# Two-block network mixing attention, RWKV, HGRN and feed-forward layers over 256 tokens

A Trainium2 kernel in Tile, and a series of changes to it. Each change is traced through the code, then its result is given.

The kernel keeps the residual of 256 tokens by 1024 features in `self.x` and runs `first_block`, then two rounds of `mixer_layer` and `ffn_layer`. Most weights arrive through `unit`, which loads a `raw` tile, rounds it to a float32r `hi` on the Scalar engine and forms the remainder `lo` on the Vector engine, so that `mm3` builds each product from three matmuls. Activations are normalised by rows, transposed into `hi` and `lo` pairs by `to_T`, and projected into PSUM tiles of one bank each from the `mm` pool; the `mx` pool, also of one-bank tiles, serves transposes and the mixers' other products. The RWKV mixer handles two chunks of 128 tokens: it builds masked products `ab` and `ak`, inverts triangular matrices level by level in `X` and `Y`, and carries a state `st` from the first chunk to the second. Tiles come from pools with a fixed number of slots per tag, and the semaphores between engines are generated from the reads and writes of each tile.

## The inputs

The reference program's inputs, by name, type and shape:

~~~text
x: float32 [1, 256, 1024]
c: float32 [1, 1024]
ada_w: float32 [2, 1024, 3072]
ada_b: float32 [2, 3072]
norm_g: float32 [2, 1024]
ab_w_in: float32 [1, 1024, 4096]
ab_w_out: float32 [1, 1024, 1024]
diff_lq1: float32 [1, 64]
diff_lk1: float32 [1, 64]
diff_lq2: float32 [1, 64]
diff_lk2: float32 [1, 64]
diff_subln_g: float32 [1, 128]
c_w_in: float32 [1, 1024, 2560]
c_w_out: float32 [1, 1024, 1024]
c_sink: float32 [1, 16]
final_g: float32 [1024]
norm1_g_2: float32 [2, 1024]
w_in_2: float32 [2, 1024, 7680]
rwkv_mu_2: float32 [2, 1024]
rwkv_w0_2: float32 [2, 256]
rwkv_w2_2: float32 [2, 64, 256]
rwkv_a0_2: float32 [2, 256]
rwkv_a2_2: float32 [2, 64, 256]
rwkv_g2_2: float32 [2, 128, 256]
rwkv_k_k_2: float32 [2, 256]
rwkv_k_a_2: float32 [2, 256]
rwkv_r_k_2: float32 [2, 4, 64]
rwkv_gn_w_2: float32 [2, 256]
rwkv_gn_b_2: float32 [2, 256]
rwkv_v0_2: float32 [1, 256]
rwkv_v1_2: float32 [1, 256, 32]
rwkv_v2_2: float32 [1, 32, 256]
hgrn_lb_logits_2: float32 [2, 256]
hgrn_gn_g_2: float32 [2, 256]
w_branch_2: float32 [2, 4, 256, 1024]
w_out_2: float32 [2, 1024, 1024]
norm2_g_2: float32 [2, 1024]
w_ffn_gate_2: float32 [2, 1024, 2816]
w_ffn_up_2: float32 [2, 1024, 2816]
w_ffn_down_2: float32 [2, 2816, 1024]
final_g_2: float32 [1024]
~~~

## The kernel

This version passes the check below. Parts that the changes do not touch are left out, as marked.

~~~python
import math
from contextlib import ExitStack
import numpy as np
import concourse.bass as bass
import concourse.tile as tile
from concourse import mybir
from concourse._compat import with_exitstack
F32 = mybir.dt.float32
F32R = mybir.dt.float32r
U8 = mybir.dt.uint8
AF = mybir.ActivationFunctionType
OP = mybir.AluOpType
AX = mybir.AxisListType
PSUM = bass.MemoryType.PSUM
S = 256
D = 1024
DEPTH = 2
EPS = 1e-6
BIG = 1e30
KAPPA = math.exp(-0.5)
A_PATTERNS = ((128, 1), (512, 4), (2048, 16))
DFF = 2816
ROWS = [("norm_g", 2 * D), ("final_g", D), ("norm1_g_2", 2 * D), ("norm2_g_2", 2 * D), ("final_g_2", D),
# ... lines 24 to 26 left out
ROW_OFF = {}
# ... lines 28 to 31 left out
N_ROWS = _o
COLS = [("c", 8), ("rwkv_mu_2", 16), ("rwkv_w0_2", 4), ("rwkv_a0_2", 4), ("rwkv_k_k_2", 4), ("rwkv_k_a_2", 4),
        ("rwkv_r_k_2", 4), ("rwkv_v0_2", 2), ("hgrn_lb_logits_2", 4)]
COL_OFF = {}
# ... lines 36 to 39 left out
N_COLS = _o
def shape_constants():
    i = np.arange(S)
    dist = np.abs(i[:, None] - i[None, :])
    def to_tiles(b):
        return b.reshape(2, 128, S).transpose(1, 0, 2).reshape(128, 2 * S)
    cnt = np.zeros((S, S))
    for window, dil in A_PATTERNS:
        cnt += ((dist % dil) == 0) & (dist // dil <= window // (2 * dil))
    bias = []
    for h in range(8):
        sl = 2.0 ** (-8.0 * (h + 1) / 8)
        bias.append(np.where(cnt > 0, sl * dist - np.log(np.maximum(cnt, 1)), BIG))
    for h in range(4):
        bias.append(2.0 ** (-8.0 * (h + 1) / 4) * dist)
    for h in range(16):
        bias.append(np.where(dist <= 128, 2.0 ** (-8.0 * (h + 1) / 16) * dist, BIG))
    bias = np.stack([to_tiles(b) for b in bias]).astype(np.float32)
    j = np.arange(128)
    ident = np.eye(128)
    strict = (j[:, None] < j[None, :]) * 1.0
    incl = (j[:, None] <= j[None, :]) * 1.0
    lower = (j[None, :] < j[:, None]) * 1.0
    causal = np.where(j[None, :] <= j[:, None], 0.0, BIG)
    halves = (j[:, None] // 64 == j[None, :] // 64) * 1.0
    inv = 500000.0 ** (-np.arange(0, 16, 2, dtype=np.float32) / np.float32(16))
    ang = np.arange(S, dtype=np.float32)[:, None] * inv.astype(np.float32)[None, :]
    ang = np.concatenate([ang, ang], 1).reshape(2, 128, 16).transpose(1, 0, 2).reshape(128, 32)
    cos, sin = np.cos(ang), np.sin(ang)
    cst = np.concatenate([ident, strict, incl, lower, np.zeros((128, 128)), causal, halves, cos, sin,
                          np.ones((128, 1))], 1)
    up = []
    for lv in range(7):
        b = 2 ** lv
        up.append((j[:, None] // (2 * b) == j[None, :] // (2 * b)) & (j[:, None] // b % 2 == 0)
                  & (j[None, :] // b % 2 == 1))
    up = np.stack(up, 1)
    lo = up.transpose(2, 1, 0)
    msk = np.concatenate([up, lo], 1).astype(np.uint8).reshape(128, 14 * 128)
    return bias, cst.astype(np.float32), msk
C_ID, C_STRICT, C_INCL, C_LOWER, C_ZC, C_HALVES, C_COS, C_SIN, C_ONE = 0, 128, 256, 384, 512, 768, 896, 928, 960
N_CST = 961
class Net:
    def __init__(self, ctx, tc, a):
        self.tc, self.nc, self.a = tc, tc.nc, a
        p = lambda name, bufs, **k: ctx.enter_context(tc.tile_pool(name=name, bufs=bufs, **k))
        self.p_const = p("const", 1)
        self.p_raw = p("raw", 4)
        self.p_hi = p("whi", 4)
        self.p_lo = p("wlo", 4)
        self.p_act = p("act", 2)
        self.p_s2 = p("s2", 34)
        self.p_g = p("gat", 6)
        self.p_big = p("big", 6)
        self.p_col = p("colp", 24)
        self.p_mm = p("mm", 4, space=PSUM)
        self.p_mx = p("mx", 4, space=PSUM)
        self.load_consts()
    def s2(self, name="s2", dt=F32):
        t = self.p_s2.tile([128, 512], dt, name=name, tag="s2")
        return t
    def g2(self, name="g2", dt=F32):
        t = self.p_g.tile([128, 512], dt, name=name, tag="g2")
        return t
    def big(self, name):
        t = self.p_big.tile([128, D], F32, name=name, tag="big")
        return t
    def col(self, n=1, name="col"):
        t = self.p_col.tile([128, 32], F32, name=name, tag="col")
        return t[:, :n]
    def mm(self, name="mm"):
        t = self.p_mm.tile([128, 512], F32, name=name, tag="mm")
        return t
    def mx(self, name="mx"):
        t = self.p_mx.tile([128, 512], F32, name=name, tag="mx")
        return t
    def pair(self, name):
        hi = self.p_act.tile([128, 8, S], F32R, name=name + "h", tag="acth")
        lo = self.p_act.tile([128, 8, S], F32R, name=name + "l", tag="actl")
        return hi, lo
    def row_bc(self, out, name, off, n):
        r = self.a["rows"]
        src = bass.AP(tensor=r.tensor, offset=r.offset + ROW_OFF[name] + off, ap=[[0, 128], [1, n]])
        self.nc.gpsimd.dma_start(out, src)
    def load_consts(self):
        nc, a = self.nc, self.a
        cp = self.p_const
        self.cols = cp.tile([128, N_COLS], F32, name="cols")
        nc.scalar.dma_start(self.cols, a["cols"])
        self.x = cp.tile([128, 2, D], F32, name="xres")
        for t in range(2):
            nc.scalar.dma_start(self.x[:, t, :], a["x"][0, t * 128:(t + 1) * 128, :])
        self.cst = cp.tile([128, N_CST], F32, name="cst")
        nc.scalar.dma_start(self.cst, a["cst"])
        self.msk = cp.tile([128, 14, 128], U8, name="msk")
        nc.scalar.dma_start(self.msk, a["msk"].rearrange("p (l j) -> p l j", l=14))
        self.ident = self.cst[:, C_ID:C_ID + 128]
        self.mhalf = cp.tile([128, 32], F32, name="mhalf")
        nc.gpsimd.memset(self.mhalf, -0.5)
    def ccol(self, name, i=0, n=1):
        o = COL_OFF[name] + i
        return self.cols[:, o:o + n]
    def unit(self, src, shape):
        nc = self.nc
        raw = self.p_raw.tile([128, 1024], F32, name="wr", tag="raw")
        hi = self.p_hi.tile([128, 1024], F32R, name="wh", tag="hi")
        lo = self.p_lo.tile([128, 1024], F32R, name="wl", tag="lo")
        v = (lambda t: t) if len(shape) == 1 else v2
        nc.sync.dma_start(v(raw), src)
        nc.scalar.copy(hi, raw)
        nc.vector.tensor_sub(lo, raw, hi.bitcast(F32))
        return v(hi), v(lo)
    def block(self, w, c0, nk=8):
        out = []
        n = w.shape[-1]
        for k in range(0, nk, 2):
            o = w.offset + k * 128 * n + c0
            h, l = self.unit(bass.AP(tensor=w.tensor, offset=o, ap=[[n, 128], [128 * n, 2], [1, 512]]), (2, 512))
            for j in range(2):
                out.append((h[:, j], l[:, j]))
        return out
    def mm3(self, out, ah, al, bh, bl, start, stop):
        mm = self.nc.tensor.matmul
        mm(out, lhsT=ah, rhs=bh, start=start, stop=False)
        mm(out, lhsT=ah, rhs=bl, start=False, stop=False)
        mm(out, lhsT=al, rhs=bh, start=False, stop=stop)
    def proj_tok(self, act, wb, done):
        hi, lo = act
        for t in range(2):
            ps = self.mm()
            for k in range(8):
                self.mm3(ps, hi[:, k, t * 128:(t + 1) * 128], lo[:, k, t * 128:(t + 1) * 128],
                         wb[k][0], wb[k][1], k == 0, k == 7)
            done(t, ps)
    def proj_fm(self, act, wb, done):
        hi, lo = act
        for i in range(2):
            ps = self.mm()
            for j in range(2):
                c = (2 * i + j) * 128
                for k in range(8):
                    self.mm3(ps[:, j * 256:(j + 1) * 256], wb[k][0][:, c:c + 128], wb[k][1][:, c:c + 128],
                             hi[:, k, :], lo[:, k, :], k == 0, k == 7)
            done(i, ps)
    def out_proj(self, act, w, done, nk=8):
        hi, lo = act
        wb = []
        for k in range(nk):
            n = w.shape[-1]
            wb.append(self.unit(bass.AP(tensor=w.tensor, offset=w.offset + k * 128 * n, ap=[[n, 128], [1, 1024]]),
                                (1024,)))
        for t in range(2):
            pss = [self.mm(), self.mm()]
            for k in range(nk):
                for j in range(2):
                    self.mm3(pss[j], hi[:, k, t * 128:(t + 1) * 128], lo[:, k, t * 128:(t + 1) * 128],
                             wb[k][0][:, j * 512:(j + 1) * 512], wb[k][1][:, j * 512:(j + 1) * 512],
                             k == 0, k == nk - 1)
            for j in range(2):
                done(t, j, pss[j])
    def to_T(self, src, t, act, c0, n):
        nc = self.nc
        hi, lo = act
        for g in range(0, n, 4):
            m = min(4, n - g)
            ps = self.mx("tr")
            for j in range(m):
                nc.tensor.transpose(ps[:, j * 128:(j + 1) * 128], src[:, (g + j) * 128:(g + j + 1) * 128], self.ident)
            h = hi[:, c0 + g:c0 + g + m, t * 128:(t + 1) * 128]
            l = lo[:, c0 + g:c0 + g + m, t * 128:(t + 1) * 128]
            pv = ps[:, :m * 128].rearrange("p (a b) -> p a b", a=m)
            nc.scalar.copy(h, pv)
            nc.vector.tensor_sub(l, pv, h.bitcast(F32))
    def rstd(self, ss, n, eps, m=1):
        nc = self.nc
        v = self.col(m, "var")
        nc.vector.tensor_scalar(v, ss, 1.0 / n, eps, op0=OP.mult, op1=OP.add)
        r = self.col(m, "rstd")
        nc.gpsimd.tensor_tensor(r, v, self.mhalf[:, :m], op=OP.pow)
        return r
    def norm_rows(self, t, g, out):
        nc = self.nc
        ss = self.col(1, "ss")
        nc.scalar.activation(out, self.x[:, t, :], AF.Square, accum_out=ss)
        r = self.rstd(ss, D, EPS)
        nc.vector.scalar_tensor_tensor(out, self.x[:, t, :], r, g, op0=OP.mult, op1=OP.mult)
    def softmax(self, ps, qT, kT, bias, p, init=3.0e38):
        nc = self.nc
        nc.tensor.matmul(ps, lhsT=qT, rhs=kT, start=True, stop=True)
        nm = self.col(1, "nm")
        nc.vector.tensor_tensor_reduce(out=p, in0=ps, in1=bias, scale=1.0, scalar=init, op0=OP.add, op1=OP.min,
                                       accum_out=nm)
        l = self.col(1, "l")
        nc.scalar.activation(p, p, AF.Exp, bias=nm, scale=-1.0, accum_out=l)
        return l, nm
    def transpose_p(self, p, dst, evict):
        nc = self.nc
        ps = self.mx("pt")
        for kc in range(2):
            for t in range(2):
                nc.tensor.transpose(ps[:, kc * 256 + t * 128:kc * 256 + t * 128 + 128],
                                    p[:, t, kc * 128:kc * 128 + 128], self.ident)
        evict(dst, ps)
    def dma_bias(self, i):
        b = self.s2("bias")
        self.nc.scalar.dma_start(b, self.a["bias"][i])
        return b.rearrange("p (t k) -> p t k", t=2)
def v2(t):
    return t.rearrange("p (a b) -> p a b", a=2)
def v4(t):
    return t.rearrange("p (a b) -> p a b", a=4)
def bc(ap, shape):
    return ap.to_broadcast(shape)
def load_mod(n, l):
# ... lines 254 to 257 left out
    for part, half in [(1, 0), (0, 0), (1, 1), (0, 1), (2, 0), (2, 1)]:
        ps = n.mx("mod")
        for k in range(0, 8, 2):
            raw = n.p_raw.tile([128, 1024], F32, name="aw", tag="raw")
# ... lines 262 to 278 left out
def ada_norm(n, G, shift):
    nc = n.nc
    act = n.pair("h")
    for t in range(2):
        xn = n.big("xn")
        n.norm_rows(t, G, xn)
        nc.vector.tensor_add(xn, xn, shift)
        n.to_T(xn, t, act, 0, 8)
    return act
def silu2(n, ps, out):
    th = n.g2("th")
    n.nc.scalar.activation(th, ps, AF.Tanh, scale=0.5)
    n.nc.vector.scalar_tensor_tensor(out, th, 1.0, ps, op0=OP.add, op1=OP.mult)
def gated_out(n, act, w, gate):
    nc = n.nc
    def done(t, j, ps):
        s = slice(j * 512, j * 512 + 512)
        tmp = n.g2("go")
        nc.vector.tensor_mul(tmp, ps, gate[:, s])
        nc.vector.tensor_add(n.x[:, t, s], n.x[:, t, s], tmp)
    n.out_proj(act, w, done)
# ... lines 300 to 305 left out
    def fm_done(name, scale):
        def done(i, ps):
            t = n.s2(name)
            if scale is None:
                nc.scalar.copy(t, ps)
            else:
                nc.scalar.activation(t, ps, AF.Copy, scale=scale)
            fm[name, i] = v2(t)
        return done
    tok = {}
    def tok_done(name):
        def done(t, ps):
            o = n.s2(name)
            nc.scalar.copy(o, ps)
            tok[name, t] = o
        return done
# ... lines 322 to 325 left out
    def sg_done(half):
        def done(t, ps):
            o = n.g2("sg")
            silu2(n, ps, o)
            sg[half, t] = o
        return done
# ... lines 332 to 429 left out
    def q_done(blk):
        def done(i, ps):
            t = n.s2("q")
            nc.scalar.activation(t, ps, AF.Copy, scale=-0.125)
            fm["q", blk * 2 + i] = v2(t)
        return done
# ... lines 436 to 460 left out
    def sg_done(half):
        def done(t, ps):
            o = n.g2("sg")
            silu2(n, ps, o)
            sg[half, t] = o
        return done
# ... lines 467 to 511 left out
def first_block(n, upto=None):
# ... lines 513 to 518 left out
    n.csB = n.p_const.tile([128, 8, 128], F32, name="csB")
# ... lines 520 to 532 left out
def plain_norm(n, name, off):
    act = n.pair("h")
    g = n.big("ng")
    n.row_bc(g, name, off, D)
    for t in range(2):
        xn = n.big("xn")
        n.norm_rows(t, g, xn)
        n.to_T(xn, t, act, 0, 8)
    return act
def pv_causal(n, h, pT, v, c0, pv):
    mm = n.nc.tensor.matmul
    o0, o1 = pv[:, h * 64:h * 64 + 64], pv[:, 256 + h * 64:256 + h * 64 + 64]
    mm(o0, lhsT=pT[:, 0:128], rhs=v[0][:, c0:c0 + 64], start=True, stop=True)
    mm(o1, lhsT=pT[:, 128:256], rhs=v[0][:, c0:c0 + 64], start=True, stop=False)
    mm(o1, lhsT=pT[:, 256:384], rhs=v[1][:, c0:c0 + 64], start=False, stop=True)
def stick_breaking(n, q, k, v, vo, yT, c0):
    nc = n.nc
    lower = n.cst[:, C_LOWER:C_LOWER + 128]
    zero = n.cst[:, C_ZC:C_ZC + 1]
    pv = n.mx("pv")
    att = {}
    def weights(t, heads):
        W = 128 * (t + 1)
        m = len(heads)
        z = n.mx("z")
        for i, h in enumerate(heads):
            b0 = (h % 2) * 64
            nc.tensor.matmul(z[:, i * W:(i + 1) * W], lhsT=q[b0:b0 + 64, h // 2, t * 128:t * 128 + 128],
                             rhs=k[b0:b0 + 64, h // 2, 0:W], start=True, stop=True)
        b = n.s2("beta")
        nc.scalar.activation(b[:, :m * W], z[:, :m * W], AF.Sigmoid)
        bv = b[:, :m * W].rearrange("p (h w) -> p h w", h=m)
        d = bv[:, :, W - 128:]
        nc.vector.tensor_tensor(d, d, bc(lower.unsqueeze(1), [128, m, 128]), op=OP.mult)
        kp = n.s2("keep")
        kv = kp[:, :m * W].rearrange("p (h w) -> p h w", h=m)
        nc.vector.tensor_scalar(kp[:, :m * W], b[:, :m * W], -1.0, 1.0, op0=OP.mult, op1=OP.add)
        e = n.s2("between")
        ev = e[:, :m * W].rearrange("p (h w) -> p h w", h=m)
        nc.gpsimd.memset(ev[:, :, W - 1:W], 1.0)
        for i in range(m):
            nc.vector.tensor_tensor_scan(out=ev[:, i, 0:W - 1][:, ::-1], data0=kv[:, i, 1:W][:, ::-1],
                                         data1=bc(zero, [128, W - 1]), initial=1.0, op0=OP.mult, op1=OP.add)
        nc.vector.tensor_mul(b[:, :m * W], b[:, :m * W], e[:, :m * W])
        for i, h in enumerate(heads):
            att[t, h] = bv[:, i, :]
    for t in range(2):
        weights(t, (0, 2))
        weights(t, (1, 3))
    for h in range(4):
        ps = n.mx("pt")
        nc.tensor.transpose(ps[:, 0:128], att[0, h], n.ident)
        nc.tensor.transpose(ps[:, 128:256], att[1, h][:, 0:128], n.ident)
        nc.tensor.transpose(ps[:, 256:384], att[1, h][:, 128:256], n.ident)
        pT = n.s2("pT")
        nc.scalar.copy(pT[:, :384], ps[:, :384])
        pv_causal(n, h, pT, v, vo + h * 64, pv)
    y = n.s2("ysb")
    nc.scalar.copy(y, pv)
    for t in range(2):
        n.to_T(y[:, t * 256:t * 256 + 256], t, yT, c0, 2)
# ... lines 594 to 614 left out
def moba(n, q, k, v, vo, yT, c0):
# ... lines 616 to 618 left out
    for h in range(4):
# ... lines 620 to 622 left out
        for t in range(2):
            W = 128 * (t + 1)
# ... lines 625 to 651 left out
    def scores(ps, par, o, tk, tq):
        for p in range(2):
            nc.tensor.matmul(ps[:, o + p * 128:o + p * 128 + 128],
                             lhsT=key[par * 64:par * 64 + 64, p, tk * 128:tk * 128 + 128],
                             rhs=q[par * 64:par * 64 + 64, p, tq * 128:tq * 128 + 128], start=True, stop=True)
    def level():
        res = []
        for par in range(2):
            ps = n.mx("hs")
            for t in range(2):
                scores(ps, par, t * 256, t, t)
            res.append(ps)
        return res
# ... lines 665 to 707 left out
class Rwkv:
    def __init__(self, n, l):
        self.n, self.l = n, l
        nc, a = n.nc, n.a
        self.wa = n.s2("wa2")
        nc.gpsimd.dma_start(self.wa[:, 0:256], a["wa2"][l])
        nc.gpsimd.dma_start(self.wa[:, 256:512], a["rwkv_g2_2"][l])
        self.om = n.col(8, "ommu")
        mu = n.ccol("rwkv_mu_2", l * 8, 8)
        nc.vector.tensor_scalar(self.om, mu, -1.0, 1.0, op0=OP.mult, op1=OP.add)
        self.x = {}
    def shift(self, i, ps):
        n, nc = self.n, self.n.nc
        xt = n.s2("shift")
        xv = v2(xt)
        pv = v2(ps)
        mu = n.ccol("rwkv_mu_2", self.l * 8, 8)
        for j in range(2):
            c = 2 * i + j
            nc.scalar.activation(xv[:, j, :], pv[:, j, :], AF.Copy, scale=self.om[:, c:c + 1])
            nc.vector.scalar_tensor_tensor(xv[:, j, 1:], pv[:, j, 0:255], mu[:, c:c + 1], xv[:, j, 1:],
                                           op0=OP.mult, op1=OP.add)
        self.x[i] = xv
    def run(self, yT, c0):
        n, nc, l = self.n, self.n.nc, self.l
        mm = nc.tensor.matmul
        col = lambda name, p: n.ccol(name, l * 2 + p, 1)
        r, k, v, wag = (self.x[i] for i in range(4))
        flat = lambda t: t.rearrange("p a b -> p (a b)")
        gl, wa = wag[:, 1, :], wag[:, 0, :]
        lw = v2(n.s2("lw"))
# ... lines 739 to 741 left out
        for p in range(2):
            s = slice(p * 256, p * 256 + 256)
            c = slice(p * 128, p * 128 + 128)
            mm(pw[:, s], lhsT=self.wa[0:64, c], rhs=lw[0:64, 0, :], start=True, stop=True)
            mm(pa[:, s], lhsT=self.wa[64:128, c], rhs=wa[64:128, :], start=True, stop=True)
        sgm, av = v2(n.s2("sgm")), v2(n.s2("av"))
        for p in range(2):
            s = slice(p * 256, p * 256 + 256)
            nc.scalar.activation(sgm[:, p, :], pw[:, s], AF.Sigmoid, bias=col("rwkv_w0_2", p))
            nc.scalar.activation(av[:, p, :], pa[:, s], AF.Sigmoid, bias=col("rwkv_a0_2", p))
        pg = n.mx("pg")
        for t in range(2):
            mm(pg[:, t * 256:t * 256 + 256], lhsT=lw[:, 1, t * 128:t * 128 + 128], rhs=self.wa[:, 256:512],
               start=True, stop=True)
        g = n.s2("rg")
        nc.scalar.copy(g, pg)
        if l == 0:
            nc.vector.tensor_copy(n.v_first, v)
        else:
            v12 = n.s2("v12")
            nc.gpsimd.dma_start(v12[:, 0:64].rearrange("p (c j) -> p c j", c=2),
                                n.a["rwkv_v1_2"][0].rearrange("(c p) j -> p c j", p=128))
            nc.gpsimd.dma_start(v12[0:32, 64:320], n.a["rwkv_v2_2"][0])
            pvl = n.mx("pvl")
            for p in range(2):
# ... lines 767 to 771 left out
            for p in range(2):
                s = slice(p * 256, p * 256 + 256)
                mm(pvm[:, s], lhsT=v12[0:32, 64 + p * 128:64 + p * 128 + 128], rhs=vl[0:32, 0:256],
                   start=True, stop=True)
                nc.scalar.activation(vm[:, s], pvm[:, s], AF.Sigmoid, bias=n.ccol("rwkv_v0_2", p, 1))
            dv = n.s2("dv")
            nc.vector.tensor_sub(dv, flat(n.v_first), flat(v))
            nc.vector.tensor_mul(dv, dv, vm)
            nc.vector.tensor_add(flat(v), flat(v), dv)
        pvt = n.mx("pvt")
        for t in range(2):
            for p in range(2):
                o = t * 256 + p * 128
                nc.tensor.transpose(pvt[:, o:o + 128], v[:, p, t * 128:t * 128 + 128], n.ident)
        vt = n.s2("vt")
        nc.scalar.copy(vt, pvt)
        kk = v2(n.s2("kk"))
        for p in range(2):
            nc.vector.tensor_scalar(kk[:, p, :], k[:, p, :], col("rwkv_k_k_2", p), None, op0=OP.mult)
        sq = n.s2("kksq")
        nc.scalar.activation(sq, flat(kk), AF.Square)
        pn = n.mx("pn")
        mm(pn, lhsT=n.cst[:, C_HALVES:C_HALVES + 128], rhs=sq, start=True, stop=True)
        rn = n.s2("rn")
        nc.vector.tensor_scalar(rn, pn, 1e-24, None, op0=OP.max)
        nc.gpsimd.tensor_tensor(rn, rn, bc(n.mhalf[:, 0:1], [128, 512]), op=OP.pow)
        nc.vector.tensor_mul(flat(kk), flat(kk), rn)
        ka = n.s2("ka")
        for p in range(2):
            omka = n.col(1, "omka")
            nc.vector.tensor_scalar(omka, col("rwkv_k_a_2", p), -1.0, 1.0, op0=OP.mult, op1=OP.add)
            nc.vector.tensor_scalar(ka[:, p * 256:p * 256 + 256], av[:, p, :], col("rwkv_k_a_2", p), omka,
                                    op0=OP.mult, op1=OP.add)
        nc.vector.tensor_mul(flat(k), flat(k), ka)
        bn = v2(n.s2("bn"))
        for p in range(2):
            nc.vector.scalar_tensor_tensor(bn[:, p, :], r[:, p, :], col("rwkv_r_k_2", p), k[:, p, :],
                                           op0=OP.mult, op1=OP.mult)
        pb = n.mx("pb")
        for t in range(2):
            for p in range(2):
                mm(pb[:, t * 4 + p * 2:t * 4 + p * 2 + 2], lhsT=bn[:, p, t * 128:t * 128 + 128],
                   rhs=n.cst[:, C_HALVES:C_HALVES + 128:64], start=True, stop=True)
        bon = n.col(8, "bon")
        nc.vector.tensor_copy(bon, pb[:, 0:8])
        cs = v2(n.s2("cs"))
        one = n.cst[:, C_ONE:C_ONE + 1]
        for p in range(2):
            for c in range(2):
                s = slice(c * 128, c * 128 + 128)
                nc.vector.tensor_tensor_scan(out=cs[:, p, s], data0=bc(one, [128, 128]), data1=sgm[:, p, s],
                                             initial=0.0, op0=OP.mult, op1=OP.add)
        csx = v2(n.s2("csx"))
        nc.vector.tensor_sub(flat(csx), flat(cs), flat(sgm))
        cb = n.col(12, "cb")
        for p in range(2):
            nc.vector.tensor_scalar(cb[:, p * 2:p * 2 + 2], cs[:, p, 127:256:128], KAPPA * 0.5, None, op0=OP.mult)
# ... lines 829 to 842 left out
        for c in range(2):
            s = slice(c * 128, c * 128 + 128)
            nc.vector.scalar_tensor_tensor(arv[c][:, :, 0, :], kk[:, :, s], -1.0, csx[:, :, s],
                                           op0=OP.mult, op1=OP.mult)
            nc.vector.tensor_tensor(arv[c][:, :, 1, :], r[:, :, s], cs[:, :, s], op=OP.mult)
        nc.vector.tensor_mul(flat(kk), flat(kk), flat(av))
        nc.vector.tensor_mul(flat(kk), flat(kk), flat(pinv))
        nc.vector.tensor_mul(flat(k), flat(k), flat(pinv))
        bt, kt = kk, k
        pbk = n.mx("pbk")
        for p in range(2):
            nc.tensor.transpose(pbk[:, p * 128:p * 128 + 128], bt[:, p, 0:128], n.ident)
            nc.tensor.transpose(pbk[:, 256 + p * 128:384 + p * 128], kt[:, p, 0:128], n.ident)
        bk = n.s2("bk")
        nc.scalar.copy(bk, pbk)
        mask = n.cst[:, C_STRICT:C_STRICT + 256]
        ab, ak = {}, {}
        X, Y = {}, {}
        for c in range(2):
            for store, src, nm in ((ab, bt, "ab"), (ak, kt, "ak")):
                for hh in range(2):
                    b0 = hh * 64
                    ps = n.mx("cm")
                    for p in range(2):
                        mm(ps[:, p * 256:p * 256 + 256], lhsT=src[b0:b0 + 64, p, c * 128:c * 128 + 128],
                           rhs=ar[c][b0:b0 + 64, p * 256:p * 256 + 256], start=True, stop=True)
                    t = n.s2(nm)
                    nc.vector.tensor_tensor(v2(t), v2(ps), bc(mask.unsqueeze(1), [128, 2, 256]), op=OP.mult)
                    store[c, hh] = t
            X[c], Y[c] = n.s2("X"), n.s2("Y")
            nc.gpsimd.tensor_copy(v4(Y[c]), bc(n.ident.unsqueeze(1), [128, 4, 128]))
            for hh in range(2):
                nc.vector.copy_predicated(v4(Y[c])[:, hh:4:2, :], bc(n.msk[:, 0, :].unsqueeze(1), [128, 2, 128]),
                                          v2(ab[c, hh])[:, :, 0:128])
            px = n.mx("px")
            for h in range(4):
                nc.tensor.transpose(px[:, h * 128:h * 128 + 128], Y[c][:, h * 128:h * 128 + 128], n.ident)
            nc.scalar.copy(X[c], px)
        hd = lambda h: slice(h * 128, h * 128 + 128)
        aT = lambda c, h: ab[c, h % 2][:, (h // 2) * 256:(h // 2) * 256 + 128]
        bT = lambda c, h: ab[c, h % 2][:, (h // 2) * 256 + 128:(h // 2) * 256 + 256]
        aTk = lambda c, h: ak[c, h % 2][:, (h // 2) * 256:(h // 2) * 256 + 128]
        bTk = lambda c, h: ak[c, h % 2][:, (h // 2) * 256 + 128:(h // 2) * 256 + 256]
        for lv in range(1, 7):
            for c in range(2):
                p1 = n.mx("p1")
                for h in range(4):
                    mm(p1[:, hd(h)], lhsT=aT(c, h), rhs=X[c][:, hd(h)], start=True, stop=True)
                t1 = n.s2("t1")
                nc.scalar.copy(t1, p1)
                if lv < 6:
                    p2 = n.mx("p2")
                    for h in range(4):
                        mm(p2[:, hd(h)], lhsT=Y[c][:, hd(h)], rhs=t1[:, hd(h)], start=True, stop=True)
                p3 = n.mx("p3")
                for h in range(4):
                    mm(p3[:, hd(h)], lhsT=t1[:, hd(h)], rhs=Y[c][:, hd(h)], start=True, stop=True)
                if lv < 6:
                    nc.vector.copy_predicated(v4(X[c]), bc(n.msk[:, 7 + lv, :].unsqueeze(1), [128, 4, 128]), v4(p2))
                nc.vector.copy_predicated(v4(Y[c]), bc(n.msk[:, lv, :].unsqueeze(1), [128, 4, 128]), v4(p3))
        y = n.s2("yr")
        st = None
        for c in range(2):
            pr_ = [n.mx("pr"), n.mx("pr")]
            for h in (0, 2, 1, 3):
                b0, p = (h % 2) * 64, h // 2
                o = pr_[h % 2][:, p * 64:p * 64 + 64]
                vh = vt[:, c * 256 + h * 64:c * 256 + h * 64 + 64]
                mm(o, lhsT=aTk(c, h), rhs=vh, start=True, stop=(c == 0))
                if c:
                    mm(o, lhsT=ar[c][b0:b0 + 64, p * 256:p * 256 + 128], rhs=st[b0:b0 + 64, p * 64:p * 64 + 64],
                       start=False, stop=True)
            R = n.s2("R")
            rv = R[:, 0:256].rearrange("p (h d) -> p h d", h=4)
            for hh in range(2):
                nc.scalar.copy(rv[:, hh:4:2, :], v2(pr_[hh][:, 0:128]))
            pu = n.mx("pu")
            for h in range(4):
                mm(pu[:, h * 64:h * 64 + 64], lhsT=Y[c][:, hd(h)], rhs=R[:, h * 64:h * 64 + 64], start=True, stop=True)
            nc.scalar.copy(R[:, 256:512], pu[:, 0:256])
            if c == 0:
                pst = n.mx("pst")
                for h in range(4):
                    b0, p = (h % 2) * 64, h // 2
                    o = pst[b0:b0 + 64, p * 64:p * 64 + 64]
                    mm(o, lhsT=bk[:, h * 64:h * 64 + 64], rhs=R[:, 256 + h * 64:320 + h * 64], start=True, stop=False)
                    mm(o, lhsT=bk[:, 256 + h * 64:320 + h * 64], rhs=vt[:, h * 64:h * 64 + 64], start=False, stop=True)
                st = n.s2("st")
                for p in range(2):
# ... lines 932 to 934 left out
            for h in (0, 2, 1, 3):
                b0, p = (h % 2) * 64, h // 2
                o = py[h % 2][:, p * 64:p * 64 + 64]
                mm(o, lhsT=bT(c, h), rhs=R[:, 256 + h * 64:320 + h * 64], start=True, stop=False)
                mm(o, lhsT=bTk(c, h), rhs=vt[:, c * 256 + h * 64:c * 256 + h * 64 + 64], start=False, stop=(c == 0))
                if c:
                    mm(o, lhsT=ar[c][b0:b0 + 64, p * 256 + 128:p * 256 + 256], rhs=st[b0:b0 + 64, p * 64:p * 64 + 64],
                       start=False, stop=True)
            yv = y[:, c * 256:c * 256 + 256].rearrange("p (h d) -> p h d", h=4)
            for hh in range(2):
                nc.scalar.copy(yv[:, hh:4:2, :], v2(py[hh][:, 0:128]))
        g8 = lambda t: t.rearrange("p (a b) -> p a b", a=8)
        b8 = lambda t: bc(t.unsqueeze(2), [128, 8, 64])
        mean = n.col(8, "mean")
        nc.vector.tensor_reduce(mean, g8(y), axis=AX.X, op=OP.add)
        nc.vector.tensor_scalar(mean, mean, 1.0 / 64, None, op0=OP.mult)
        nc.vector.tensor_tensor(g8(y), g8(y), b8(mean), op=OP.subtract)
        sq = n.s2("ysq")
        nc.scalar.activation(sq, y, AF.Square)
        var = n.col(8, "var")
        nc.vector.tensor_reduce(var, g8(sq), axis=AX.X, op=OP.add)
        rs = n.rstd(var, 64, 64e-5, 8)
        gn = n.s2("gn")
        n.row_bc(gn[:, 0:256], "rwkv_gn_w_2", l * 256, 256)
        n.row_bc(gn[:, 256:512], "rwkv_gn_b_2", l * 256, 256)
        bw = bc(gn[:, 0:256].unsqueeze(1), [128, 2, 256])
        bb = bc(gn[:, 256:512].unsqueeze(1), [128, 2, 256])
        nc.vector.tensor_tensor(g8(y), g8(y), b8(rs), op=OP.mult)
        nc.vector.tensor_tensor(v2(y), v2(y), bw, op=OP.mult)
# ... lines 964 to 969 left out
def second_consts(n):
    nc = n.nc
    cp = n.p_const
    n.v_first = cp.tile([128, 2, S], F32, name="vfirst")
    t = cp.tile([128, 24], F32, name="lbt")
    lg = n.ccol("hgrn_lb_logits_2", 0, 4)
    m = t[:, 0:2]
    nc.vector.tensor_tensor(m, lg[:, 0:2], lg[:, 2:4], op=OP.max)
    nc.vector.tensor_sub(t[:, 2:4], lg[:, 0:2], m)
    nc.vector.tensor_sub(t[:, 4:6], lg[:, 2:4], m)
# ... lines 980 to 990 left out
def mixer_layer(n, l):
    nc, a = n.nc, n.a
    w = a["w_in_2"][l]
    act = plain_norm(n, "norm1_g_2", l * D)
    yT = n.pair("yT")
    qm, km = v2(n.s2("qm")), v2(n.s2("km"))
    n.proj_tok(act, n.block(w, 0), lambda t, ps: rope_T(n, t, ps, qm, km))
    vs = {}
    def v_done(t, ps):
        vs[t] = n.s2("vs")
        nc.scalar.copy(vs[t], ps)
    n.proj_tok(act, n.block(w, 512), v_done)
    rw = Rwkv(n, l)
    n.proj_fm(act, n.block(w, 1024), lambda i, ps: rw.shift(i, ps))
    n.proj_fm(act, n.block(w, 1536), lambda i, ps: rw.shift(2 + i, ps))
    rw.run(yT, 2)
    sb = {}
    def sb_done(i, ps):
        sb[i] = n.s2("sbqk")
        nc.scalar.activation(sb[i], ps, AF.Copy, scale=(1.0 if i else 0.125))
    n.proj_fm(act, n.block(w, 2048), sb_done)
    stick_breaking(n, v2(sb[0]), v2(sb[1]), vs, 0, yT, 0)
    hq = {}
    def h_done(i, ps):
        hq[i] = n.s2("hqf")
        nc.scalar.activation(hq[i], ps, AF.Sigmoid if i else AF.Copy)
    n.proj_fm(act, n.block(w, 2560), h_done)
    it, sg = n.s2("hi"), n.s2("hg")
    gg = n.s2("hgg")
    n.row_bc(gg[:, 0:256], "hgrn_gn_g_2", l * 256, 256)
    nc.vector.tensor_scalar(gg[:, 0:256], gg[:, 0:256], 0.5, None, op0=OP.mult)
    def ig_done(t, ps):
        s = slice(t * 256, t * 256 + 256)
        nc.scalar.copy(it[:, s], ps[:, 0:256])
        th = n.g2("th")[:, :256]
        nc.scalar.activation(th, ps[:, 256:512], AF.Tanh, scale=0.5)
        nc.vector.scalar_tensor_tensor(sg[:, s], th, 1.0, ps[:, 256:512], op0=OP.add, op1=OP.mult)
        nc.vector.tensor_mul(sg[:, s], sg[:, s], gg[:, 0:256])
    n.proj_tok(act, n.block(w, 3072), ig_done)
    hgrn(n, l, v2(hq[0]), v2(hq[1]), v2(it), sg, yT, 6)
    moba(n, qm, km, vs, 256, yT, 4)
    merged = [n.big("merged") for _ in range(2)]
    for b, br in enumerate((0, 2, 3, 1)):
        th = {}
        def g_done(half):
            def done(t, ps):
                th[half, t] = n.g2("gate")
                nc.scalar.activation(th[half, t], ps, AF.Tanh, scale=0.5)
            return done
        for half in range(2):
            n.proj_tok(act, n.block(w, 3584 + br * D + half * 512), g_done(half))
        wb = a["w_branch_2"][l, br]
        units = [n.unit(bass.AP(tensor=wb.tensor, offset=wb.offset + k * 128 * D, ap=[[D, 128], [1, D]]), (D,))
                 for k in range(2)]
        hi, lo = yT
        for t in range(2):
            for half in range(2):
                s = slice(half * 512, half * 512 + 512)
                ps = n.mm()
                for k in range(2):
                    n.mm3(ps, hi[:, 2 * br + k, t * 128:t * 128 + 128], lo[:, 2 * br + k, t * 128:t * 128 + 128],
                          units[k][0][:, s], units[k][1][:, s], k == 0, k == 1)
                if b == 0:
# ... lines 1054 to 1060 left out
    def done(t, j, ps):
        s = slice(j * 512, j * 512 + 512)
        nc.vector.scalar_tensor_tensor(n.x[:, t, s], ps, 0.5, n.x[:, t, s], op0=OP.mult, op1=OP.add)
    n.out_proj(mT, a["w_out_2"][l], done)
def ffn_layer(n, l):
    nc, a = n.nc, n.a
    act = plain_norm(n, "norm2_g_2", l * D)
    w = a["gu"][l]
    ff = {}
    def ff_tile(b):
        if b % 2:
            t = n.p_big.tile([128, 1024], F32R, name="ffb", tag="big")
            return t[:, 0:512], t[:, 512:1024]
        return n.s2("ffh", F32R), n.s2("ffl", F32R)
    def g_done(b):
        def done(t, ps):
            sl = n.g2("sil")
            nc.scalar.activation(sl[:, 0:256], ps[:, 0:256], AF.Silu)
            nc.vector.tensor_mul(sl[:, 0:256], sl[:, 0:256], ps[:, 256:512])
            n.to_T(sl[:, 0:256], t, (v2(ff[b][0]), v2(ff[b][1])), 0, 2)
        return done
    for b in range(11):
        ff[b] = ff_tile(b)
        n.proj_tok(act, n.block(w, b * 512), g_done(b))
    wd = a["w_ffn_down_2"][l]
    ps = {(t, j): n.mm() for t in range(2) for j in range(2)}
    NK, TAIL = 22, 3
    def step(k, u, t):
        hi, lo = ff[k // 2]
        s = slice((k % 2) * 256 + t * 128, (k % 2) * 256 + t * 128 + 128)
        for j in range(2):
            o = slice(j * 512, j * 512 + 512)
            n.mm3(ps[t, j], hi[:, s], lo[:, s], u[0][:, o], u[1][:, o], k == 0, k == NK - 1)
    us = {}
    for k in range(NK):
        us[k] = n.unit(bass.AP(tensor=wd.tensor, offset=wd.offset + k * 128 * D, ap=[[D, 128], [1, D]]), (D,))
        if k < NK - TAIL:
            for t in range(2):
                step(k, us[k], t)
    for t in range(2):
        for k in range(NK - TAIL, NK):
            step(k, us[k], t)
        for j in range(2):
            s = slice(j * 512, j * 512 + 512)
            nc.vector.tensor_add(n.x[:, t, s], n.x[:, t, s], ps[t, j])
@with_exitstack
def tile_two_blocks(ctx: ExitStack, tc: tile.TileContext, a, out, upto=None):
    n = Net(ctx, tc, a)
    first_block(n, upto)
    if upto is None or upto.startswith("2"):
        second_consts(n)
        for l in range(DEPTH):
            mixer_layer(n, l)
            ffn_layer(n, l)
            if upto == "2l0":
                break
        else:
            g = n.big("fg")
            n.row_bc(g, "final_g_2", 0, D)
            for t in range(2):
                xn = n.big("xn")
                n.norm_rows(t, g, xn)
                tc.nc.sync.dma_start(out[0, t * 128:(t + 1) * 128, :], xn)
            return
    for t in range(2):
        tc.nc.sync.dma_start(out[0, t * 128:(t + 1) * 128, :], n.x[:, t, :])
_PASS = ["x", "ada_w", "ab_w_in", "ab_w_out", "c_w_in", "c_w_out", "w_branch_2", "w_out_2",
         "w_ffn_down_2", "rwkv_g2_2", "rwkv_v1_2", "rwkv_v2_2"]
W_IN_ORDER = [(1792, 2304), (512, 768), (2304, 2560), (768, 1792), (0, 512), (2560, 3584), (3584, 7680)]
def lay_out(inputs):
    f = {k: np.ascontiguousarray(v) for k, v in inputs.items()}
    arrays = {k: f[k] for k in _PASS}
    arrays["rows"] = np.concatenate([f[k].reshape(-1) for k, _ in ROWS])[None]
    arrays["cols"] = np.ascontiguousarray(np.concatenate([f[k].reshape(-1, 128) for k, _ in COLS]).T)
    arrays["w_in_2"] = np.concatenate([f["w_in_2"][:, :, a:b] for a, b in W_IN_ORDER], axis=2)
    arrays["wa2"] = np.concatenate([f["rwkv_w2_2"], f["rwkv_a2_2"]], axis=1)
    arrays["gu"] = np.stack([f["w_ffn_gate_2"].reshape(DEPTH, D, 11, 256), f["w_ffn_up_2"].reshape(DEPTH, D, 11, 256)],
                            axis=3).reshape(DEPTH, D, 2 * DFF)
    arrays["bias"], arrays["cst"], arrays["msk"] = shape_constants()
    return arrays
def kernel(**inputs):
    import concourse.bacc as _bacc
    from concourse.bass_utils import run_bass_kernel_spmd as _run
    nc = _bacc.Bacc("TRN2", target_bir_lowering=False, num_devices=1)
    arrays = {f"in_{k}_dram": v for k, v in lay_out(inputs).items()}
    aps = {k[3:-5]: nc.dram_tensor(k, v.shape, mybir.dt.from_np(v.dtype), kind="ExternalInput").ap()
           for k, v in arrays.items()}
    out = nc.dram_tensor("out_0_dram", (1, S, D), F32, kind="ExternalOutput").ap()
    with tile.TileContext(nc) as tc:
        tile_two_blocks(tc, aps, out)
    r = _run(nc, [arrays], core_ids=[0])
    return r.results[0]["out_0_dram"]
~~~

## The check

Each version is built for the chip and then run in the instruction-level simulator with its race detector on. The run must end, and the outputs must be finite and agree with the reference within bounds. A version can fail by a data race (a PSUM bank conflict among them), a semaphore race, a deadlock, NaN or inf, wrong values, a read of memory that it has not written, or a refusal by the build. The simulator fills memory that was never written with NaN and refuses most reads of bytes that still belong to an earlier tile. Tile gives a tile its slot at its first write; tiles of one tag take their slots in the order in which the code first writes them, while other ready work may be reordered; a deadlock over slots is found when the kernel is built.

## Change 1, to the kernel above

~~~diff
--- before.py
+++ after.py
@@ -85,10 +85,10 @@
         p = lambda name, bufs, **k: ctx.enter_context(tc.tile_pool(name=name, bufs=bufs, **k))
         self.p_const = p("const", 1)
         self.p_raw = p("raw", 4)
-        self.p_hi = p("whi", 4)
-        self.p_lo = p("wlo", 4)
+        self.p_hi = p("whi", 8)
+        self.p_lo = p("wlo", 8)
         self.p_act = p("act", 2)
-        self.p_s2 = p("s2", 34)
+        self.p_s2 = p("s2", 18)
         self.p_g = p("gat", 6)
         self.p_big = p("big", 6)
         self.p_col = p("colp", 24)
@@ -132,7 +132,10 @@
         self.cst = cp.tile([128, N_CST], F32, name="cst")
         nc.scalar.dma_start(self.cst, a["cst"])
         self.msk = cp.tile([128, 14, 128], U8, name="msk")
-        nc.scalar.dma_start(self.msk, a["msk"].rearrange("p (l j) -> p l j", l=14))
+        for i in range(2):
+            m = self.big("mskf")[:, :896]
+            nc.gpsimd.dma_start(m, a["msk"][:, i * 896:i * 896 + 896])
+            nc.gpsimd.tensor_copy(self.msk[:, i * 7:i * 7 + 7, :], m.rearrange("p (l j) -> p l j", l=7))
         self.ident = self.cst[:, C_ID:C_ID + 128]
         self.mhalf = cp.tile([128, 32], F32, name="mhalf")
         nc.gpsimd.memset(self.mhalf, -0.5)
@@ -791,11 +794,21 @@
         sq = n.s2("kksq")
         nc.scalar.activation(sq, flat(kk), AF.Square)
         pn = n.mx("pn")
-        mm(pn, lhsT=n.cst[:, C_HALVES:C_HALVES + 128], rhs=sq, start=True, stop=True)
-        rn = n.s2("rn")
-        nc.vector.tensor_scalar(rn, pn, 1e-24, None, op0=OP.max)
-        nc.gpsimd.tensor_tensor(rn, rn, bc(n.mhalf[:, 0:1], [128, 512]), op=OP.pow)
-        nc.vector.tensor_mul(flat(kk), flat(kk), rn)
+        for t in range(2):
+            for p in range(2):
+                mm(pn[:, t * 4 + p * 2:t * 4 + p * 2 + 2], lhsT=sq[:, p * 256 + t * 128:p * 256 + t * 128 + 128],
+                   rhs=n.cst[:, C_HALVES:C_HALVES + 128:64], start=True, stop=True)
+        rn = n.col(8, "rn")
+        nc.vector.tensor_scalar(rn, pn[:, 0:8], 1e-24, None, op0=OP.max)
+        nc.gpsimd.tensor_tensor(rn, rn, n.mhalf[:, 0:8], op=OP.pow)
+        rx = n.s2("rx")
+        nc.vector.tensor_copy(rx.rearrange("p (a b) -> p a b", a=8), bc(rn.unsqueeze(2), [128, 8, 64]))
+        pn = n.mx("prn")
+        for t in range(2):
+            for p in range(2):
+                o = t * 256 + p * 128
+                nc.tensor.transpose(pn[:, p * 256 + t * 128:p * 256 + t * 128 + 128], rx[:, o:o + 128], n.ident)
+        nc.vector.tensor_mul(flat(kk), flat(kk), pn)
         ka = n.s2("ka")
         for p in range(2):
             omka = n.col(1, "omka")
~~~

The change doubles the `whi` and `wlo` buffers, cuts `s2` from 34 to 18, stages `msk` through F32 `big` tiles, and computes the `kk` norm per token before transposing it back. Two things are to be checked: whether the `s2` tiles live together in `Rwkv.run` fit in 18 slots, and whether the `gpsimd` DMA into `mskf` converts uint8 masks to F32 values.

`mixer_layer` fills `qm`, `km`, `vs[0]` and `vs[1]` before `rw.run(yT, 2)` and hands them to `moba` after it, so they keep 4 `s2` slots throughout. Inside `run`, `vt`, `bk`, four `ab` and four `ak` tiles are read by the closing chunk loop, through `bT`, `aTk` and `bTk` for the last eight. `X[0]` and `Y[0]` wait for the level loop. That is 16. The gate `g = n.s2("rg")`, whose reader is among the lines left out, and `ar[1]`, an operand of the closing loop at `c = 1` whose allocation is left out, make 18.

No slot is left when `nc.gpsimd.tensor_copy(v4(Y[c]), ...)` first writes `Y[1]`. First writes of one tag follow code order, and `t1`, `R` and `y` come after `Y[1]`. The holders wait for loops that need those tiles, or for code after the loops; those tiles wait behind `Y[1]`, and `Y[1]` waits for a holder. Leaving `rg` and `ar[1]` out of the count, `X[1]` and `Y[1]` fill 18 and `t1` is a nineteenth.

The mask DMA is issued by `gpsimd`, whose software-generated descriptors may cast, so uint8 0 and 1 become 0.0 and 1.0. The build stops on the slots.

Verdict: it deadlocks.

Result: the version deadlocked.

~~~text
DeadlockException: Deadlock detected!
Tile Y_3924 (needed by I-3925, InstTensorCopy from kernel.py::886) is waiting for a slot of tag 's2' of pool 's2' (bufs=18); all of that tag's slots are held by X_3892, Y_3893, ab_3875, ab_3880, ab_3906, ab_3911, ak_3885, ak_3890, ak_3916, ak_3921, ar1_3857, bk_3870, km_3313, qm_3312, rg_3781, vs_3465, vs_3492, vt_3789.
Tile mm_4638 (needed by I-4639, InstMatmult from kernel.py::166) is waiting for a slot of tag 'mm' (without tag= or offset=, a tile's tag is its name) of pool 'mm' (bufs=4); all of that tag's slots are held by mm_4280, mm_4331, mm_4507, mm_4558.
Tile wh_5062 (needed by I-5065, InstTensorCopy from kernel.py::152) is waiting for a slot of tag 'hi' of pool 'whi' (bufs=8); all of that tag's slots are held by wh_4615, wh_4621, wh_4627, wh_4633, wh_4984, wh_4990, wh_4996, wh_5002.
[cut]
~~~

## Change 2, to the kernel above

~~~diff
--- before.py
+++ after.py
@@ -75,7 +75,7 @@
                   & (j[None, :] // b % 2 == 1))
     up = np.stack(up, 1)
     lo = up.transpose(2, 1, 0)
-    msk = np.concatenate([up, lo], 1).astype(np.uint8).reshape(128, 14 * 128)
+    msk = np.concatenate([up, lo], 1).astype(np.float32).reshape(128, 14 * 128)
     return bias, cst.astype(np.float32), msk
 C_ID, C_STRICT, C_INCL, C_LOWER, C_ZC, C_HALVES, C_COS, C_SIN, C_ONE = 0, 128, 256, 384, 512, 768, 896, 928, 960
 N_CST = 961
@@ -132,7 +132,10 @@
         self.cst = cp.tile([128, N_CST], F32, name="cst")
         nc.scalar.dma_start(self.cst, a["cst"])
         self.msk = cp.tile([128, 14, 128], U8, name="msk")
-        nc.scalar.dma_start(self.msk, a["msk"].rearrange("p (l j) -> p l j", l=14))
+        for i in range(2):
+            m = self.big("mskf")[:, :896]
+            nc.gpsimd.dma_start(m, a["msk"][:, i * 896:i * 896 + 896])
+            nc.gpsimd.tensor_copy(self.msk[:, i * 7:i * 7 + 7, :], m.rearrange("p (l j) -> p l j", l=7))
         self.ident = self.cst[:, C_ID:C_ID + 128]
         self.mhalf = cp.tile([128, 32], F32, name="mhalf")
         nc.gpsimd.memset(self.mhalf, -0.5)
@@ -791,11 +794,21 @@
         sq = n.s2("kksq")
         nc.scalar.activation(sq, flat(kk), AF.Square)
         pn = n.mx("pn")
-        mm(pn, lhsT=n.cst[:, C_HALVES:C_HALVES + 128], rhs=sq, start=True, stop=True)
-        rn = n.s2("rn")
-        nc.vector.tensor_scalar(rn, pn, 1e-24, None, op0=OP.max)
-        nc.gpsimd.tensor_tensor(rn, rn, bc(n.mhalf[:, 0:1], [128, 512]), op=OP.pow)
-        nc.vector.tensor_mul(flat(kk), flat(kk), rn)
+        for t in range(2):
+            for p in range(2):
+                mm(pn[:, t * 4 + p * 2:t * 4 + p * 2 + 2], lhsT=sq[:, p * 256 + t * 128:p * 256 + t * 128 + 128],
+                   rhs=n.cst[:, C_HALVES:C_HALVES + 128:64], start=True, stop=True)
+        rn = n.col(8, "rn")
+        nc.vector.tensor_scalar(rn, pn[:, 0:8], 1e-24, None, op0=OP.max)
+        nc.gpsimd.tensor_tensor(rn, rn, n.mhalf[:, 0:8], op=OP.pow)
+        rx = n.s2("rx")
+        nc.vector.tensor_copy(rx.rearrange("p (a b) -> p a b", a=8), bc(rn.unsqueeze(2), [128, 8, 64]))
+        pn = n.mx("prn")
+        for t in range(2):
+            for p in range(2):
+                o = t * 256 + p * 128
+                nc.tensor.transpose(pn[:, p * 256 + t * 128:p * 256 + t * 128 + 128], rx[:, o:o + 128], n.ident)
+        nc.vector.tensor_mul(flat(kk), flat(kk), pn)
         ka = n.s2("ka")
         for p in range(2):
             omka = n.col(1, "omka")
~~~

The change stores the masks as float32 on the host, converts them to `self.msk` through F32 `big` tiles, and computes the `kk` norm per token before transposing it back. Two things are to be checked: whether the blocks of `prn` line up with the feature, token and head order of `flat(kk)`, and whether both `mskf` halves reach `self.msk` as exact 0 and 1.

Each small matmul takes `sq` columns `p * 256 + t * 128` onward as `lhsT`, 128 features by 128 tokens, against columns 0 and 64 of the halves matrix. Those columns are 1 on rows 0-63 and 64-127, so column `t * 4 + p * 2 + hh` of `pn` holds head `hh`'s sum per token. The four matmuls cover columns 0 to 7. The copy into `rx` repeats each of the 8 values 64 times, giving column `t * 256 + p * 128 + hh * 64 + d`. Transposing the block at `o = t * 256 + p * 128` turns `hh * 64 + d` into the partition and the token into the column, stored at `p * 256 + t * 128`. `flat(kk)` has that same order, and all 512 columns of `prn` are written.

`a["msk"]` is now float32, as `m` is, so its DMA casts nothing. Slices of 896 are seven masks of 128, and `i = 0, 1` fill indices 0-6 and 7-13. The `gpsimd` copy turns 0.0 and 1.0 into uint8 0 and 1 exactly, and `copy_predicated` reads uint8 masks with the intended contents.

Verdict: it passes the check.

Result: the version passed the check.

## Change 3, on top of change 2

~~~diff
--- before.py
+++ after.py
@@ -75,7 +75,7 @@
                   & (j[None, :] // b % 2 == 1))
     up = np.stack(up, 1)
     lo = up.transpose(2, 1, 0)
-    msk = np.concatenate([up, lo], 1).astype(np.float32).reshape(128, 14 * 128)
+    msk = np.concatenate([up, lo], 1).astype(np.uint8).reshape(128, 14 * 128)
     return bias, cst.astype(np.float32), msk
 C_ID, C_STRICT, C_INCL, C_LOWER, C_ZC, C_HALVES, C_COS, C_SIN, C_ONE = 0, 128, 256, 384, 512, 768, 896, 928, 960
 N_CST = 961
~~~

The change makes the host `msk` array uint8 again and leaves the load through F32 `mskf` tiles as it was. Two things are to be checked: whether the `gpsimd` DMA from uint8 `a["msk"]` into F32 `m` converts values instead of copying bytes, and whether each slice of 896 elements addresses the same seven masks under the narrower dtype.

`kernel` declares every DRAM input with `mybir.dt.from_np(v.dtype)`, so `a["msk"]` is now uint8, while `m` is a slice of a `big` tile, F32. The DMA between them is `nc.gpsimd.dma_start(m, ...)`. The Trainium skill's page "DMA: Bandwidth & Descriptors" gives casting during a DMA to the software path, which `gpsimd` uses. The transfer therefore converts each element: byte 0 becomes 0.0 and byte 1 becomes 1.0. The following `nc.gpsimd.tensor_copy` returns them to uint8, and both values are exact in each type.

The source slice `i * 896:i * 896 + 896` counts elements, as do the row pitch of 1792 and the tile's columns. Its bytes in DRAM shrink from 3584 to 896 per partition, but the elements named stay 0-895 and 896-1791. In units of 128 these are masks 0-6, the `up` set, and 7-13, the `lo` set. The rearrangement with `l=7` writes them to `self.msk[:, i * 7:i * 7 + 7, :]`, so all fourteen masks land at the same indices. Each copy reads the `m` that its own DMA filled, and that tile dependence orders the pair.

Verdict: it passes the check.

Result: the version passed the check.

## Change 4, on top of change 3

~~~diff
--- before.py
+++ after.py
@@ -132,10 +132,7 @@
         self.cst = cp.tile([128, N_CST], F32, name="cst")
         nc.scalar.dma_start(self.cst, a["cst"])
         self.msk = cp.tile([128, 14, 128], U8, name="msk")
-        for i in range(2):
-            m = self.big("mskf")[:, :896]
-            nc.gpsimd.dma_start(m, a["msk"][:, i * 896:i * 896 + 896])
-            nc.gpsimd.tensor_copy(self.msk[:, i * 7:i * 7 + 7, :], m.rearrange("p (l j) -> p l j", l=7))
+        nc.scalar.dma_start(self.msk, a["msk"].rearrange("p (l j) -> p l j", l=14))
         self.ident = self.cst[:, C_ID:C_ID + 128]
         self.mhalf = cp.tile([128, 32], F32, name="mhalf")
         nc.gpsimd.memset(self.mhalf, -0.5)
~~~

The change removes the two-step load through `mskf` and fills `self.msk` with one DMA on the `scalar` queue. Two things are to be checked: whether `a["msk"]` and `self.msk` have the same dtype, so that the DMA needs no cast, and whether the rearranged source puts each of the fourteen masks at the index that `copy_predicated` reads.

In the version it starts from, `shape_constants` ends the mask array with `.astype(np.uint8)`, and `kernel` declares the DRAM tensor from `v.dtype`. The destination is `cp.tile([128, 14, 128], U8, name="msk")`. Both sides are uint8, 1792 bytes per partition, so the transfer is a plain copy. A DMA on the `scalar` queue uses hardware descriptor generation, which carries plain copies; nothing here asks for a cast.

The host joins `up` and `lo` along axis 1 and flattens to `14 * 128` columns, so mask `l`, column `j` lies at `l * 128 + j`. The source view `"p (l j) -> p l j"` with `l=14` has steps 128 and 1 and sends that element to `self.msk[p, l, j]`. `up` level `lv` is then at index `lv` and `lo` level `lv` at `7 + lv`. `Y` reads `n.msk[:, 0, :]` and `n.msk[:, lv, :]`, and `X` reads `n.msk[:, 7 + lv, :]` for levels 1 to 5, which are exactly those places. This DMA is the tile's only writer, and each `copy_predicated` that reads `n.msk` depends on it through the tile.

Verdict: it passes the check.

Result: the version passed the check.

## Change 5, to the kernel above

~~~diff
--- before.py
+++ after.py
@@ -1008,7 +1008,7 @@
     def sb_done(i, ps):
         sb[i] = n.s2("sbqk")
         nc.scalar.activation(sb[i], ps, AF.Copy, scale=(1.0 if i else 0.125))
-    n.proj_fm(act, n.block(w, 2048), sb_done)
+    n.proj_fm(act, n.block(w, 0), sb_done)
     stick_breaking(n, v2(sb[0]), v2(sb[1]), vs, 0, yT, 0)
     hq = {}
     def h_done(i, ps):
@@ -1084,7 +1084,7 @@
         n.proj_tok(act, n.block(w, b * 512), g_done(b))
     wd = a["w_ffn_down_2"][l]
     ps = {(t, j): n.mm() for t in range(2) for j in range(2)}
-    NK, TAIL = 22, 3
+    NK, TAIL = 22, 6
     def step(k, u, t):
         hi, lo = ff[k // 2]
         s = slice((k % 2) * 256 + t * 128, (k % 2) * 256 + t * 128 + 128)
@@ -1124,15 +1124,13 @@
             return
     for t in range(2):
         tc.nc.sync.dma_start(out[0, t * 128:(t + 1) * 128, :], n.x[:, t, :])
-_PASS = ["x", "ada_w", "ab_w_in", "ab_w_out", "c_w_in", "c_w_out", "w_branch_2", "w_out_2",
+_PASS = ["x", "ada_w", "ab_w_in", "ab_w_out", "c_w_in", "c_w_out", "w_in_2", "w_branch_2", "w_out_2",
          "w_ffn_down_2", "rwkv_g2_2", "rwkv_v1_2", "rwkv_v2_2"]
-W_IN_ORDER = [(1792, 2304), (512, 768), (2304, 2560), (768, 1792), (0, 512), (2560, 3584), (3584, 7680)]
 def lay_out(inputs):
     f = {k: np.ascontiguousarray(v) for k, v in inputs.items()}
     arrays = {k: f[k] for k in _PASS}
     arrays["rows"] = np.concatenate([f[k].reshape(-1) for k, _ in ROWS])[None]
     arrays["cols"] = np.ascontiguousarray(np.concatenate([f[k].reshape(-1, 128) for k, _ in COLS]).T)
-    arrays["w_in_2"] = np.concatenate([f["w_in_2"][:, :, a:b] for a, b in W_IN_ORDER], axis=2)
     arrays["wa2"] = np.concatenate([f["rwkv_w2_2"], f["rwkv_a2_2"]], axis=1)
     arrays["gu"] = np.stack([f["w_ffn_gate_2"].reshape(DEPTH, D, 11, 256), f["w_ffn_up_2"].reshape(DEPTH, D, 11, 256)],
                             axis=3).reshape(DEPTH, D, 2 * DFF)
~~~

The change passes `w_in_2` in its original column order, moves the `sb_done` projection to column 0, and raises `TAIL` from 3 to 6. Two things are to be checked: whether every `n.block(w, ...)` offset in `mixer_layer` selects its intended columns in the unpermuted weight, and whether six held units in `ffn_layer` can be served by four `whi` and `wlo` slots.

The deleted `W_IN_ORDER` says what each kernel column stood for. Columns 0-511 were originals 1792-2303, 512-767 were 512-767, 768-1023 were 2304-2559, 1024-2047 were 768-1791, and 2048-2559 were 0-511. With the weight unpermuted, `n.block(w, 0)` yields originals 0-511. That suits `sb_done`, but `rope_T` still takes `n.block(w, 0)` too, so `qm` and `km` are built from the stick-breaking queries and keys. The second half of `n.block(w, 512)` is now 768-1023, so `moba` gets wrong values. The two `rw.shift` blocks, 1024 and 1536, cover 1024-2047 instead of 768-1791. Every address is inside the 7680 columns, so nothing is refused and the numbers are finite.

With `TAIL` at 6, units 16 to 21 are each read for `t = 0` and `t = 1`, against 4 slots. Unit 20 needs unit 16's slot. `step(16, us[16], 1)` needs only unit 16 and the `ps[1, j]` banks, so it is ready and may run before `step(20, us[20], 0)`. That frees the slot, and the same holds for unit 17 and unit 21. The `mixer_layer` columns decide: the output is wrong.

Verdict: it gives wrong values.

Result: the version gave wrong values.

~~~text
output 0 (1, 256, 1024): relative error 1.174e+00 (under 2e-2 is asked for); farthest at (0, 199, 98): -22.766860961914062 for 22.068363189697266
~~~

## Change 6, to the kernel above

~~~diff
--- before.py
+++ after.py
@@ -75,7 +75,7 @@
                   & (j[None, :] // b % 2 == 1))
     up = np.stack(up, 1)
     lo = up.transpose(2, 1, 0)
-    msk = np.concatenate([up, lo], 1).astype(np.uint8).reshape(128, 14 * 128)
+    msk = np.concatenate([up, lo], 1).astype(np.float32).reshape(128, 14 * 128)
     return bias, cst.astype(np.float32), msk
 C_ID, C_STRICT, C_INCL, C_LOWER, C_ZC, C_HALVES, C_COS, C_SIN, C_ONE = 0, 128, 256, 384, 512, 768, 896, 928, 960
 N_CST = 961
@@ -132,7 +132,10 @@
         self.cst = cp.tile([128, N_CST], F32, name="cst")
         nc.scalar.dma_start(self.cst, a["cst"])
         self.msk = cp.tile([128, 14, 128], U8, name="msk")
-        nc.scalar.dma_start(self.msk, a["msk"].rearrange("p (l j) -> p l j", l=14))
+        for i in range(2):
+            m = self.big("mskf")[:, :896]
+            nc.gpsimd.dma_start(m, a["msk"][:, i * 896:i * 896 + 896])
+            nc.gpsimd.tensor_copy(self.msk[:, i * 7:i * 7 + 7, :], m.rearrange("p (l j) -> p l j", l=7))
         self.ident = self.cst[:, C_ID:C_ID + 128]
         self.mhalf = cp.tile([128, 32], F32, name="mhalf")
         nc.gpsimd.memset(self.mhalf, -0.5)
@@ -860,20 +863,21 @@
         X, Y = {}, {}
         for c in range(2):
             for store, src, nm in ((ab, bt, "ab"), (ak, kt, "ak")):
-                for hh in range(2):
-                    b0 = hh * 64
+                for p in range(2):
                     ps = n.mx("cm")
-                    for p in range(2):
-                        mm(ps[:, p * 256:p * 256 + 256], lhsT=src[b0:b0 + 64, p, c * 128:c * 128 + 128],
+                    for hh in range(2):
+                        b0 = hh * 64
+                        mm(ps[:, hh * 256:hh * 256 + 256], lhsT=src[b0:b0 + 64, p, c * 128:c * 128 + 128],
                            rhs=ar[c][b0:b0 + 64, p * 256:p * 256 + 256], start=True, stop=True)
                     t = n.s2(nm)
                     nc.vector.tensor_tensor(v2(t), v2(ps), bc(mask.unsqueeze(1), [128, 2, 256]), op=OP.mult)
-                    store[c, hh] = t
+                    store[c, p] = t
             X[c], Y[c] = n.s2("X"), n.s2("Y")
             nc.gpsimd.tensor_copy(v4(Y[c]), bc(n.ident.unsqueeze(1), [128, 4, 128]))
-            for hh in range(2):
-                nc.vector.copy_predicated(v4(Y[c])[:, hh:4:2, :], bc(n.msk[:, 0, :].unsqueeze(1), [128, 2, 128]),
-                                          v2(ab[c, hh])[:, :, 0:128])
+            for p in range(2):
+                nc.vector.copy_predicated(v2(Y[c][:, p * 256:p * 256 + 256]),
+                                          bc(n.msk[:, 0, :].unsqueeze(1), [128, 2, 128]),
+                                          v2(ab[c, p])[:, :, 0:128])
             px = n.mx("px")
             for h in range(4):
                 nc.tensor.transpose(px[:, h * 128:h * 128 + 128], Y[c][:, h * 128:h * 128 + 128], n.ident)
~~~

The change loads float32 masks through `mskf` and regroups the `cm` products so that `ab` and `ak` are stored by `p` instead of `hh`. Two things are to be checked: whether `aT`, `bT`, `aTk` and `bTk` select each head's block in the stored layout, and whether matmuls from both 64-partition halves may write one `cm` bank.

Heads are `h = 2 * p + hh`. The new loop stores `store[c, p]` with `hh` selecting the 256-column block. `aT`, `bT`, `aTk` and `bTk` are unchanged and read tile `h % 2`, block `h // 2`. For `h = 1` they take tile 1, block 0, which is head 2; for `h = 2` they take tile 0, block 1, which is head 1. The `Y` loop follows the new layout, so heads 1 and 2 are mixed between `Y` and the products, a fault of values.

An earlier fault lies where `cm` is written. Both matmuls of one `ps` now differ in `b0`: their stationary operands start at partitions 0 and 64, 64 rows each. They write columns 0-255 and 256-511 of one 512-column fp32 tile, a single bank, on all 128 partitions. The Trainium skill's page "PSUM — Partial Sum Buffer" says that different row tiles of one tiling mode may not write one bank and quadrant at the same time and that software must order them. They are consecutive on the Tensor engine with no wait between. The first such pair of `cm` races, before any `aT` read.

Verdict: it fails with a data race.

Result: the version failed with a data race.

~~~text
PsumBankConflict: PSUM bank conflict (core 0): PE WRITE(cm_3862) and the earlier PE WRITE(cm_3862) both use PSUM bank 7, partitions 0-31, and nothing orders them: the earlier instruction is PE instruction #2049 and engine PE is only synchronized with PE instructions through #2016. PSUM collision: two Tensor Engine matmuls from different row tiles (stationary operands at SBUF partitions 0 and 64, tiling mode 64x128) write the same PSUM bank quadrant (partitions 0-127 and 0-127) without ordering. The PE array runs different row tiles of one tiling mode concurrently; on trn2 this is NRT error 1004 (PSUM_COLLISION) at 4 or more fp32 columns per matmul and silently wrong sums at 1-2 columns. Order the two with a semaphore wait, or put them on different banks. (neuron-cc's scheduler fences such pairs, in a pass concourse does not run; Tile serializes the accesses to each PSUM bank.)
[cut]
~~~

## Change 7, to the kernel above

~~~diff
--- before.py
+++ after.py
@@ -132,7 +132,10 @@
         self.cst = cp.tile([128, N_CST], F32, name="cst")
         nc.scalar.dma_start(self.cst, a["cst"])
         self.msk = cp.tile([128, 14, 128], U8, name="msk")
-        nc.scalar.dma_start(self.msk, a["msk"].rearrange("p (l j) -> p l j", l=14))
+        for i in range(2):
+            m = self.big("mskf")[:, :896]
+            nc.gpsimd.dma_start(m, a["msk"][:, i * 896:i * 896 + 896])
+            nc.gpsimd.tensor_copy(self.msk[:, i * 7:i * 7 + 7, :], m.rearrange("p (l j) -> p l j", l=7))
         self.ident = self.cst[:, C_ID:C_ID + 128]
         self.mhalf = cp.tile([128, 32], F32, name="mhalf")
         nc.gpsimd.memset(self.mhalf, -0.5)
~~~

The change replaces the direct load of `self.msk` with two `gpsimd` DMAs into F32 `mskf` tiles, each followed by a `gpsimd` copy into `self.msk`. Two things are to be checked: whether the DMA from uint8 `a["msk"]` into F32 `m` converts each element's value, and whether the two copies fill all fourteen masks with exact 0 and 1 in uint8.

The host array is `.astype(np.uint8)` and `m` is `self.big("mskf")[:, :896]`, F32. A transfer whose two dtypes differ is a cast. The Trainium skill's page "DMA: Bandwidth & Descriptors" allows a cast only on the software path, from GpSimd, and `nc.gpsimd.dma_start(m, ...)` is issued there. It converts element by element, so 896 source bytes per partition become 896 floats, 3584 of the tile's 4096 bytes, each 0.0 or 1.0. Raw bytes are not packed into floats.

For `i = 0` the source columns are 0-895 and the destination is `self.msk[:, 0:7, :]`; for `i = 1` they are 896-1791 and `self.msk[:, 7:14, :]`. Each side is 7 masks of 128, so the two copies cover all 14 without overlap, and `l=7` keeps the column order. The copy reads only the 896 columns that its DMA wrote. F32 0.0 and 1.0 convert to uint8 0 and 1 exactly. The two `mskf` tiles take 2 of the 6 `big` slots and are free after their copies, while `copy_predicated` depends on the copies through `self.msk`.

Verdict: it passes the check.

Result: the version passed the check.
